# A change to a kernel

A Trainium2 kernel in Tile. Each change is traced through the code before it is run; then its result is given, and at the end why.

## The inputs

From the reference program:

~~~python
D_MODEL = 2048
BATCH = 1
SEQ = 256
DEPTH = 1
DA_HEADS = 4
DA_HD = 64
DA_W = DA_HEADS * 2 * DA_HD
SW_HEADS = 8
SW_KV = 2
SW_HD = 64
WINDOW = 128
SW_QW = SW_HEADS * SW_HD
SW_KW = SW_KV * SW_HD
MB_HEADS = 8
MB_HD = 64
MB_W = MB_HEADS * MB_HD
MB_BLOCK = 256
MB_TOPK = 3
MB_CHUNK = 32
Q_BLOCK = 128
N_BUCKETS = 32
MAX_DIST = 128
N_ATT_HEADS = DA_HEADS + SW_HEADS + MB_HEADS
N_BRANCH = 3
IN_W = 3 * DA_W + SW_QW + 2 * SW_KW + 3 * MB_W + N_BRANCH * D_MODEL
D_FF = 5632
CONV_W = 3
EPS = 1e-6
DEPTH_2 = 2
N_MIXERS = 2
GRID_W = 64
N_META = 16
NORM_EPS = 1e-6
ATTN_HEADS = 16
ATTN_KV_HEADS = 8
ATTN_GROUP = ATTN_HEADS // ATTN_KV_HEADS
ATTN_HEAD_DIM = 128
ATTN_WIDTH = ATTN_HEADS * ATTN_HEAD_DIM
ATTN_KV_WIDTH = ATTN_KV_HEADS * ATTN_HEAD_DIM
ATTN_IN = 2 * ATTN_WIDTH + 2 * ATTN_KV_WIDTH
ROPE_THETA = 10000.0
ROPE_AXIS_DIM = ATTN_HEAD_DIM // 2
GLA_HEADS = 4
GLA_KEY_DIM = D_MODEL // 2
GLA_VALUE_DIM = D_MODEL
GLA_HEAD_K = GLA_KEY_DIM // GLA_HEADS
def setup_inputs(seed=0):
    out = dict(first_inputs(seed))
    for name, value in second_inputs(seed + 1).items():
        if name != "x":
            out[name + "_2"] = value
    return out
def setup_inputs(seed=0):
    import zlib
    import numpy as np
    out = dict(_drawn_inputs(seed))
    spreads = {}
    factors = {'sinks': 4.641,
     'post_ffn_g': 3.465,
     'post_norm_2': 3.469,
     'attn_q_norm_2': 8.0,
     'attn_k_norm_2': 8.0,
     'gla_gk_bias_2': 2.671,
     'gla_o_norm_2': 6.124}
    for name, (base, spread) in spreads.items():
        noise = np.random.default_rng([zlib.crc32(name.encode()), seed]).standard_normal(out[name].shape)
        drawn = base * np.exp(spread * noise) if base else spread * noise
        out[name] = __import__('jax').numpy.asarray(drawn.astype(out[name].dtype))
    for name, factor in factors.items():
        out[name] = (out[name] * factor).astype(out[name].dtype)
    return out
~~~

## The kernel

This version passes the check below. Parts that the changes do not touch are left out, as marked.

~~~python
import math
from contextlib import ExitStack
import numpy as np
import concourse.bass as bass
import concourse.tile as tile
from concourse import mybir
F32 = mybir.dt.float32
F32R = mybir.dt.float32r
AF = mybir.ActivationFunctionType
ALU = mybir.AluOpType
AX = mybir.AxisListType
PSUM = bass.MemoryType.PSUM
DRAM = bass.MemoryType.DRAM
P = 128
D = 2048
S = 256
NM = 16
T2 = S + NM
DFF = 5632
EPS = 1e-6
NEG = -1e30
NT1 = [(0, 128), (128, 128)]
NT2 = [(0, 128), (128, 128), (256, 16)]
_COLS = [
# ... lines 25 to 29 left out
COL = {}
# ... lines 31 to 34 left out
NCOL = _n
class Net:
    def __init__(self, tc, ctx, d, out):
        self.tc, self.nc, self.d, self.out = tc, tc.nc, d, out
        self.const = ctx.enter_context(tc.tile_pool(name="const", bufs=1))
        self.wp = ctx.enter_context(tc.tile_pool(name="wp", bufs=1))
        self.gp = ctx.enter_context(tc.tile_pool(name="gp", bufs=1))
        self.sm = ctx.enter_context(tc.tile_pool(name="sm", bufs=1))
        self.dr = ctx.enter_context(tc.tile_pool(name="dr", bufs=1, space=DRAM))
        self.alt = 0
    def grp(self, T, name, dt=F32, n=4):
        return self.gp.tile([P, n, T], dt, tag="g", bufs=NG, name=name)
    def mm(self, name):
        return self.ps.tile([P, 512], F32, tag="mm", bufs=self.n_mm, name=name)
    def ms(self, name):
        return self.ps.tile([P, 512], F32, tag="ms", bufs=self.n_ms, name=name)
    def small(self, shape, name, bufs=2, dt=F32):
        return self.sm.tile(shape, dt, tag=name, bufs=bufs, name=name)
    def temp(self, shape, name, bufs=2, dt=F32):
        return self.tmp.tile(shape, dt, tag=name, bufs=bufs, name=name)
    def col(self, name, i=0):
        c = COL[name] + i
        return self.cols[:, c:c + 1]
    def colb(self, name, i, n, T):
        c = COL[name] + i
        return self.cols[:, c:c + n, None].to_broadcast([P, n, T])
    def copy(self, out, in_):
        self.alt ^= 1
        if self.alt:
            self.nc.scalar.activation(out, in_, AF.Copy)
        else:
            self.nc.vector.tensor_copy(out, in_)
    def wquad(self, w, g, q, ncols=512, kc=4):
        nc = self.nc
        raw = self.wp.tile([P, 4, 512], F32, tag="raw", bufs=RAWB, name="raw")
        nc.sync.dma_start(raw[:, :kc, :ncols], w[g, q].rearrange("p (k c) -> p k c", c=ncols))
        parts = []
        for j in range(0, kc, 2):
            wh = self.wp.tile([P, 2, 512], F32R, tag="wh", bufs=HLB, name="wh")
            wl = self.wp.tile([P, 2, 512], F32R, tag="wl", bufs=HLB, name="wl")
            r = raw[:, j:j + 2, :ncols]
            nc.scalar.activation(wh[:, :, :ncols], r, AF.Copy)
            nc.vector.tensor_sub(wl[:, :, :ncols], r, wh[:, :, :ncols].bitcast(F32))
            for i in range(2):
                parts.append((wh[:, i, :ncols], wl[:, i, :ncols]))
        return parts
    def gemm(self, w, g, KQ, ah, al, T, ncols=512, t0=0, name="mm", kc=4):
        nc = self.nc
        nch = (ncols + P - 1) // P
        per = 2 if T == S else 1
        tiles = [self.mm(f"{name}{i}") for i in range((nch + per - 1) // per)]
        for q in range(KQ):
            for j, (wh, wl) in enumerate(self.wquad(w, g, q, ncols, kc)):
                h, l = ah[q][:, j, t0:t0 + T], al[q][:, j, t0:t0 + T]
                first, last = (q == 0 and j == 0), (q == KQ - 1 and j == kc - 1)
                for c in range(nch):
                    m = min(P, ncols - c * P)
                    o = tiles[c // per][:m, (c % per) * T:(c % per) * T + T]
                    end = last and (c % per == per - 1 or c == nch - 1)
                    cs = slice(c * P, c * P + m)
                    nc.tensor.matmul(o, wh[:, cs], h, start=first and c % per == 0, stop=False, skip_group_check=True)
                    nc.tensor.matmul(o, wh[:, cs], l, start=False, stop=False, skip_group_check=True)
                    nc.tensor.matmul(o, wl[:, cs], h, start=False, stop=end, skip_group_check=True)
        out = []
        for i, t in enumerate(tiles):
            n = min(per, nch - i * per)
            out.append((t[:, :n * T].rearrange("p (c t) -> p c t", t=T), i * per, n))
        return out
    def gemm_tok(self, w, g, KQ, ah, al, name="mt"):
        nc = self.nc
        tiles = [self.mm(f"{name}{i}") for i in range(2)]
        for q in range(KQ):
            for j, (wh, wl) in enumerate(self.wquad(w, g, q)):
                first, last = (q == 0 and j == 0), (q == KQ - 1 and j == 3)
                for t in range(2):
                    h, l = ah[q][:, j, t * P:t * P + P], al[q][:, j, t * P:t * P + P]
                    nc.tensor.matmul(tiles[t], h, wh, start=first, stop=False)
                    nc.tensor.matmul(tiles[t], l, wh, start=False, stop=False)
                    nc.tensor.matmul(tiles[t], h, wl, start=False, stop=last)
        return tiles
    def rcols(self, sq, toks, inv_d, name="rc"):
        return self.rcols_n([sq], toks, inv_d, name)
    def rcols_n(self, sqs, toks, inv_d, name):
        nc = self.nc
        n = len(toks)
        pc = self.ms("pc")
        c = self.small([P, 16], name + "c")
        if toks[-1][1] < P:
            nc.vector.memset(c[:, :n * len(sqs)], 1.0)
        for i, sq in enumerate(sqs):
            for j, (t0, m) in enumerate(toks):
                nc.tensor.matmul(pc[:m, i * n + j:i * n + j + 1], sq[:, t0:t0 + m], self.ones[:, 0:1], start=True, stop=True)
        pv = pc[:, :n * len(sqs)].rearrange("p (i j) -> p i j", j=n)
        cv = c[:, :n * len(sqs)].rearrange("p (i j) -> p i j", j=n)
        full = n if toks[-1][1] == P else n - 1
        nc.vector.tensor_scalar(cv[:, :, :full], pv[:, :, :full], inv_d, EPS, op0=ALU.mult, op1=ALU.add)
        if full < n:
            m = toks[-1][1]
            nc.vector.tensor_scalar(cv[:m, :, full:], pv[:m, :, full:], inv_d, EPS, op0=ALU.mult, op1=ALU.add)
        r = self.small([P, 16], name)
        nc.gpsimd.tensor_tensor(r[:, :n * len(sqs)], c[:, :n * len(sqs)], self.mhalf[:, :n * len(sqs)], op=ALU.pow)
        return r
    def bcast(self, r, i0, toks, out):
        for j, (t0, m) in enumerate(toks):
            self.nc.tensor.matmul(out[:, t0:t0 + m], r[:m, i0 + j:i0 + j + 1].to_broadcast([m, P]), self.ident[:m, :m],
                                  start=True, stop=True)
    def rrow(self, sq, T, inv_d, name):
        toks = NT1 if T == S else NT2
        r = self.rcols(sq, toks, inv_d)
        pb = self.ms("pb")
        self.bcast(r, 0, toks, pb)
        R = self.small([P, T2], name, bufs=1)
        self.nc.vector.tensor_copy(R[:, :T], pb[:, :T])
        return R[:, :T], r
    def split(self, x, gname, gi, hi, lo, T, n=4):
        nc = self.nc
        for i in range(n):
            g = self.col(gname, gi + i)
            nc.scalar.activation(hi[:, i, :], x[:, i, :], AF.Copy, scale=g)
            nc.vector.scalar_tensor_tensor(lo[:, i, :], x[:, i, :], g, hi[:, i, :].bitcast(F32), op0=ALU.mult, op1=ALU.subtract)
    def sumsq(self, acc, x, T, first, n=4):
        nc = self.nc
        sq = self.grp(T, "sq")
        nc.scalar.activation(sq[:, :n, :T], x, AF.Square)
        for i in range(n):
            if first and i == 0:
                nc.vector.tensor_copy(acc, sq[:, 0, :T])
            else:
                nc.vector.tensor_add(acc, acc, sq[:, i, :T])
    def out_norm(self, w, KQ, yh, yl, T, gname, name):
        nc = self.nc
        acc = self.small([P, T2], "acc", bufs=2)[:, :T]
        zs = []
        for g in range(4):
            z = self.grp(T, f"{name}z{g}")
            zs.append(z)
            for b, (pv, c0, n) in enumerate(self.gemm(w, g, KQ, yh, yl, T, name=name)):
                sq = self.small([P, 2, T2], "sqz", bufs=1)
                nc.scalar.activation(sq[:, :n, :T], pv, AF.Square)
                for i in range(n):
                    nc.vector.tensor_scalar(z[:, c0 + i, :], pv[:, i, :], self.col(gname, g * 4 + c0 + i), None, op0=ALU.mult)
                for i in range(n):
                    if g == 0 and c0 + i == 0:
                        nc.vector.tensor_copy(acc, sq[:, 0, :T])
                    else:
                        nc.vector.tensor_add(acc, acc, sq[:, i, :T])
        R, _ = self.rrow(acc, T, 1.0 / D, "Rz")
        return zs, R
    def resid(self, zs, R, xs, T, gname, name):
        nc = self.nc
        hs, ls = [], []
        acc = self.small([P, T2], "acc", bufs=2)
        for g in range(4):
            z, x = zs[g], xs[g]
            hi, lo = self.grp(x.shape[2], f"{name}h{g}", F32R), self.grp(x.shape[2], f"{name}l{g}", F32R)
            step = 1 if g == 0 else 4
            for i in range(0, 4, step):
                zz = z[:, i:i + step, :T]
                nc.vector.tensor_mul(zz, zz, R[:, None, :].to_broadcast([P, step, T]))
                nc.vector.tensor_add(x[:, i:i + step, :T], x[:, i:i + step, :T], zz)
                for k in range(i, i + step):
                    gc = self.col(gname, g * 4 + k)
                    nc.scalar.activation(hi[:, k, :], x[:, k, :], AF.Copy, scale=gc)
                    nc.vector.scalar_tensor_tensor(lo[:, k, :], x[:, k, :], gc, hi[:, k, :].bitcast(F32), op0=ALU.mult, op1=ALU.subtract)
            self.sumsq(acc[:, :x.shape[2]], x, x.shape[2], g == 0)
            hs.append(hi)
            ls.append(lo)
        Rn, rc = self.rrow(acc[:, :xs[0].shape[2]], xs[0].shape[2], 1.0 / D, "Rn")
        return hs, ls, Rn, rc
    def evac(self, out, pv, R, n, T, scale=None):
        Rb = R[:, None, :T].to_broadcast([P, n, T])
        if scale is None:
            self.nc.vector.tensor_mul(out, pv, Rb)
        else:
            self.nc.vector.scalar_tensor_tensor(out, pv, scale, Rb, op0=ALU.mult, op1=ALU.mult)
    def consts(self):
        nc, d = self.nc, self.d
        self.cols = self.const.tile([P, NCOL], F32, name="cols")
        nc.gpsimd.dma_start(self.cols, d["cols"])
        self.ident = self.const.tile([P, P], F32, name="ident")
        nc.gpsimd.dma_start(self.ident, d["ident"])
        self.ones = self.const.tile([P, 1], F32, name="ones")
        nc.vector.memset(self.ones, 1.0)
        self.mhalf = self.const.tile([P, 16], F32, name="mhalf")
        nc.vector.memset(self.mhalf, -0.5)
    def bias_rows(self):
        nc, d = self.nc, self.d
        W = 384
        tab = self.gp.tile([32, 20], F32, tag="g", bufs=NG, name="tab")
        oh = self.gp.tile([32, W], F32, tag="g", bufs=NG, name="oh")
        mk = self.gp.tile([20, W], F32, tag="g", bufs=NG, name="mk")
# ... lines 226 to 228 left out
        pb = self.ms("pbias")
        nc.tensor.matmul(pb[:20, :W], tab, oh, start=True, stop=True)
        nc.vector.tensor_add(mk, mk, pb[:20, :W])
        rows = self.dr.tile([20, W], F32, name="rows")
        nc.gpsimd.dma_start(rows, mk)
        skew = self.dr.tile([20, P * (W + 1)], F32, name="skew")
# ... lines 235 to 237 left out
    def bias_tile(self, h0):
        W = 384
        t = self.grp(S, f"bias{h0}")
        sk = self.skew[h0:h0 + 4, :P * W].rearrange("h (p w) -> p h w", w=W)[:, :, P - 1:P - 1 + S]
        self.nc.gpsimd.dma_start(t, sk)
        return t
    def softmax4(self, maps, sinks=None):
        nc = self.nc
        E = self.temp([P, 4, 384], "E", bufs=2)
# ... lines 247 to 274 left out
    def scaled(self, E, ri, i):
        for t, sl in ((0, slice(0, 256)), (1, slice(256, 384))):
            c = 2 * i + t
            self.nc.vector.tensor_scalar(E[:, i, sl], E[:, i, sl], ri[:, c:c + 1], None, op0=ALU.mult)
    def pv(self, pr, v, out):
        nc = self.nc
        pt = self.ms("pt")
        nc.tensor.transpose(pt[:, 0:128], pr[:, 256:384], self.ident)
        nc.tensor.transpose(pt[:, 128:256], pr[:, 0:128], self.ident)
        nc.tensor.transpose(pt[:, 256:384], pr[:, 128:256], self.ident)
        pts = self.temp([P, 384], "pts", bufs=2)
        self.copy(pts, pt[:, :384])
        nc.tensor.matmul(out[:, 0:256], v[:, 0, :], pts[:, 0:256], start=True, stop=False)
        nc.tensor.matmul(out[:, 128:256], v[:, 1, :], pts[:, 256:384], start=False, stop=True)
    def to_parts(self, x, name, T=S):
        hi, lo = self.grp(T, name + "h", F32R), self.grp(T, name + "l", F32R)
        return hi, lo
    def put_parts(self, x, hi, lo):
        self.nc.scalar.activation(hi, x, AF.Copy)
        self.nc.vector.tensor_sub(lo, x, hi.bitcast(F32))
    def block1_mix(self):
        nc, d = self.nc, self.d
        w_in = d["w_in"]
        xs, ah, al = [], [], []
        acc = self.small([P, T2], "acc", bufs=2)
# ... lines 300 to 309 left out
        R, rc = self.rrow(acc[:, :S], S, 1.0 / D, "Rn")
# ... lines 311 to 327 left out
        nc.gpsimd.dma_start(snk, d["sinks"].partition_broadcast(P))
        def proj(gi, name, scale=None, ncols=512):
            t = self.grp(S, name)
            for pv, c0, n in self.gemm(w_in, gi, 4, ah, al, S, name=name) if ncols == 512 else \
                    self.gemm(d["w_in_b"], 0, 4, ah, al, S, ncols=ncols, name=name):
                self.evac(t[:, c0:c0 + n, :], pv, R, n, S, scale)
            return t
        def proj_tok(gi, name):
            v = self.gp.tile([P, 2, 512], F32, tag="g", bufs=NG, name=name)
            for t, pt in enumerate(self.gemm_tok(w_in, gi, 4, ah, al, name)):
                nc.vector.tensor_scalar(v[:, t, :], pt, rc[:, t:t + 1], None, op0=ALU.mult)
            return v
# ... lines 340 to 387 left out
        vb = self.gp.tile([P, 2, P], F32, tag="g", bufs=NG, name="vb")
# ... lines 389 to 394 left out
        qc, kc, vc = proj(4, "qc", 0.125), proj(5, "kc"), proj_tok(6, "vc")
# ... lines 396 to 402 left out
        for b, (w_o, yh, yl) in enumerate(((d["w_oa"], yah, yal), (d["w_ob"], ybh, ybl), (d["w_oc"], ych, ycl))):
            for g in range(4):
# ... lines 405 to 413 left out
                for pv, c0, n in self.gemm(w_o, g, 1, [yh], [yl], S, name="wo"):
                    thv, mv = th[:, c0:c0 + n, :], mix[g][:, c0:c0 + n, :]
                    dst = mv if b == 0 else thv
                    nc.vector.scalar_tensor_tensor(dst, thv, 1.0, pv, op0=ALU.add, op1=ALU.mult)
                    if b:
                        nc.vector.tensor_add(mv, mv, thv)
        mh, ml = [], []
        for g in range(4):
            hi, lo = self.grp(S, f"mh{g}", F32R), self.grp(S, f"ml{g}", F32R)
            nc.scalar.activation(hi, mix[g], AF.Copy, scale=0.5)
            nc.vector.scalar_tensor_tensor(lo, mix[g], 0.5, hi.bitcast(F32), op0=ALU.mult, op1=ALU.subtract)
            mh.append(hi)
            ml.append(lo)
        dump(self, "mix", mh, ml)
        zs, Rz = self.out_norm(d["w_out"], 4, mh, ml, S, "post_mix_g", "wout")
        xs = []
        for g in range(4):
            x = self.grp(S, f"xr{g}")
            nc.gpsimd.dma_start(x, d["x"][:, 4 * g:4 * g + 4, :])
            xs.append(x)
        return zs, Rz, xs
    def stash(self, xs, name):
        t = self.dr.tile([P, 16, xs[0].shape[2]], F32, name=name)
        for g in range(4):
            self.nc.gpsimd.dma_start(t[:, 4 * g:4 * g + 4, :], xs[g])
        return t
    def unstash(self, t, name, meta=None):
        xs = []
        T = t.shape[2]
        for g in range(4):
            x = self.grp(T if meta is None else T2, f"{name}{g}")
            self.nc.gpsimd.dma_start(x[:, :, :T], t[:, 4 * g:4 * g + 4, :])
            if meta is not None:
                self.nc.gpsimd.dma_start(x[:, :, T:], meta[:, 4 * g:4 * g + 4, :])
            xs.append(x)
        return xs
    def ffn(self, zs, Rz, xs):
        nc, d = self.nc, self.d
        ah, al, R, _ = self.resid(zs, Rz, xs, S, "pre_ffn_g", "f")
        dump(self, "x1", xs)
        x1 = self.stash(xs, "x1")
        fh, fl = [], []
        def conv(gi, c_base, name):
            u = self.temp([P, 4, S + 2], "u")
            nc.vector.memset(u[:, :, 0:2], 0.0)
            t = self.temp([P, 4, S], "cv", bufs=3)
            for pv, c0, n in self.gemm(d["w_up"], gi, 4, ah, al, S, name=name):
                self.evac(u[:, c0:c0 + n, 2:], pv, R, n, S)
                for c in range(c0, c0 + n):
                    k = c_base + c
                    nc.vector.tensor_scalar(t[:, c, :], u[:, c, 2:], self.col("conv_w2", k), self.col("conv_b", k),
                                            op0=ALU.mult, op1=ALU.add)
                    nc.vector.scalar_tensor_tensor(t[:, c, :], u[:, c, 1:S + 1], self.col("conv_w1", k), t[:, c, :],
                                                   op0=ALU.mult, op1=ALU.add)
                    nc.vector.scalar_tensor_tensor(t[:, c, :], u[:, c, 0:S], self.col("conv_w0", k), t[:, c, :],
                                                   op0=ALU.mult, op1=ALU.add)
            return t
        for i in range(11):
            gt = conv(2 * i, 4 * i, "gt")
            nc.scalar.activation(gt, gt, AF.Gelu_apprx_tanh)
            vl = conv(2 * i + 1, 44 + 4 * i, "vl")
            nc.vector.tensor_mul(gt, gt, vl)
            hi, lo = self.grp(S, f"fh{i}", F32R), self.grp(S, f"fl{i}", F32R)
            self.put_parts(gt, hi, lo)
            fh.append(hi)
            fl.append(lo)
        dump(self, "act", fh, fl)
        zs, Rz = self.out_norm(d["w_down"], 11, fh, fl, S, "post_ffn_g", "wdn")
        return zs, Rz, self.unstash(x1, "x1r", d["meta"])
    def attn2(self, zs, Rz, xs):
        nc, d = self.nc, self.d
        ah, al, R, _ = self.resid(zs, Rz, xs, S, "pre_norm0", "a")
        dump(self, "h0", xs)
        h0 = self.stash(xs, "h0")
        w = d["attn_w_in"]
        rope = self.grp(T2, "rope", n=2)
        nc.gpsimd.dma_start(rope, d["rope"])
        tabs = {}
        for n in ("q", "k"):
            t = self.temp([P, 2, T2], "rope" + n, bufs=1)
            nc.vector.tensor_scalar(t[:, 0], rope[:, 0], self.col(n + "_norm"), None, op0=ALU.mult)
            nc.vector.tensor_scalar(t[:, 1], rope[:, 1], self.col(n + "_norm_s"), None, op0=ALU.mult)
            tabs[n] = t
        def proj(gi, name):
            t = self.grp(T2, name)
            for pv, c0, n in self.gemm(w, gi, 4, ah, al, T2, name=name):
                self.evac(t[:, c0:c0 + n, :], pv, R, n, T2)
            return t
        def rotated(x, n, name):
            sq = self.grp(T2, name + "sq")
            nc.scalar.activation(sq, x, AF.Square)
            rot = self.grp(T2, name + "rot")
            for a, b in ((0, 32), (32, 0), (64, 96), (96, 64)):
                nc.gpsimd.dma_start(rot[a:a + 32], x[b:b + 32])
            t = tabs[n]
            nc.vector.tensor_mul(rot, rot, t[:, None, 1, :].to_broadcast([P, 4, T2]))
            nc.vector.tensor_mul(x, x, t[:, None, 0, :].to_broadcast([P, 4, T2]))
            nc.vector.tensor_add(x, x, rot)
            return sq
        ks, vs = [], []
# ... lines 514 to 523 left out
        vt = [self.gp.tile([P, 2, 512], F32, tag="g", bufs=NG, name=f"vt{t}") for t in range(3)]
        for i in range(2):
            v = proj(6 + i, f"v{i}")
            for t, (t0, m) in enumerate(NT2):
                pt = self.ms("pt")
                for c in range(4):
                    nc.tensor.transpose(pt[:m, c * P:(c + 1) * P], v[:, c, t0:t0 + m], self.ident)
                self.copy(vt[t][:m, i], pt[:m])
        os = []
        smeta = None
        for i in range(4):
            q = proj(i, f"q{i}")
            sq = rotated(q, "q", f"q{i}")
            rq = self.rcols_n([sq[:, c, :] for c in range(4)], NT1, 1.0 / P, "rq")
            qs = self.temp([P, 8], "qs")
            nc.vector.tensor_scalar(qs, rq[:, :8], P ** -0.5, None, op0=ALU.mult)
            if i % 2 == 0:
                smeta = self.ps.tile([P, 512], F32, tag="sm2", bufs=1, name="smeta")
            qm = self.temp([P, 2, 4 * NM], "qm")
            nc.vector.tensor_copy(qm[:, 0].rearrange("p (h t) -> p h t", h=4), q[:, :, S:T2])
            nc.vector.tensor_copy(qm[:, 1].rearrange("p (h t) -> p h t", h=4), sq[:, :, S:T2])
            for j in range(2):
                r0 = 64 * (i % 2) + 32 * j
                nc.tensor.matmul(smeta[r0:r0 + 32, 0:T2], qm[:, 0, 32 * j:32 * j + 32], ks[i // 2][:, 2 * (i % 2) + j, :],
                                 start=True, stop=True)
                nc.tensor.matmul(smeta[r0:r0 + 32, T2:T2 + 1], qm[:, 1, 32 * j:32 * j + 32], self.ones, start=True, stop=True)
            o = self.grp(T2, f"o{i}")
            os.append(o)
            for j in range(2):
                g = 2 * i + j
                k = ks[g // 4][:, g % 4, :]
                E = self.temp([P, 4, T2], "E")
# ... lines 556 to 590 left out
            E = self.temp([P, 4, T2], "E")
# ... lines 592 to 605 left out
            self.copy(pts[:16, 256:384], pt[:16, 256:384])
            po = self.ms("po")
            for a in range(4):
                g = 2 * (i - 1) + a
                cs = slice((g % 4) * P, (g % 4) * P + P)
                for b, (t0, m) in enumerate(NT2):
                    nc.tensor.matmul(po[:, 32 * a:32 * a + 32], vt[b][:m, g // 4, cs], pts[:m, b * P + 32 * a:b * P + 32 * a + 32],
                                     start=b == 0, stop=b == 2)
            for a in range(2):
                self.copy(os[i - 1 + a][:, :, S:T2], po[:, 64 * a:64 * a + 64].rearrange("p (h t) -> p h t", h=4))
        yh, yl = self.gated(os, w, 8, ah, al, R, T2)
        dump(self, "y0", yh, yl)
        zs, Rz = self.out_norm(d["attn_w_out"], 4, yh, yl, T2, "post_norm0", "wao")
        return zs, Rz, self.unstash(h0, "h0r")
    def gated(self, os, w, gi, ah, al, R, T):
        nc = self.nc
        yh, yl = [], []
        for i, o in enumerate(os):
            for pv, c0, n in self.gemm(w, gi + i, 4, ah, al, T, name="gate"):
                z = self.temp([P, n, T], "sz")
                s = self.temp([P, n, T], "ss", bufs=1)
                self.evac(z, pv, R, n, T)
                nc.scalar.activation(s, z, AF.Tanh, scale=0.5)
                nc.vector.scalar_tensor_tensor(s, s, 1.0, z, op0=ALU.add, op1=ALU.mult)
                ov = o[:, c0:c0 + n, :]
                nc.vector.scalar_tensor_tensor(ov, ov, 0.5, s, op0=ALU.mult, op1=ALU.mult)
            hi, lo = self.grp(T, f"yh{i}", F32R), self.grp(T, f"yl{i}", F32R)
            self.put_parts(o, hi, lo)
            yh.append(hi)
            yl.append(lo)
        return yh, yl
    def gla(self, zs, Rz, xs):
        nc, d = self.nc, self.d
        ah, al, R, _ = self.resid(zs, Rz, xs, T2, "pre_norm1", "g")
        dump(self, "h1", xs)
        h1 = self.stash([x[:, :, :S] for x in xs], "h1")
        w = d["gla_w_in"]
        tri = self.gp.tile([P, 6, P], F32, tag="g", bufs=NG, name="tri")
        nc.gpsimd.dma_start(tri, d["tri"])
        tri16 = self.temp([16, 16], "tri16", bufs=1)
        nc.gpsimd.dma_start(tri16, d["tri16"])
        le = self.temp([P, P], "le", bufs=1, dt=mybir.dt.int32)
        nc.gpsimd.dma_start(le, d["le"])
        up = self.gp.tile([33, 2, 512], F32, tag="g", bufs=NG, name="up0")
        up1 = self.gp.tile([33, 2, 512], F32, tag="g", bufs=NG, name="up1")
        ups = (up, up1)
        for i in range(2):
            nc.gpsimd.dma_start(ups[i], d["gk_up"][i].rearrange("r (a c) -> r a c", a=2))
        lr = self.temp([33, T2], "lr", bufs=1)
        nc.vector.memset(lr[32:33, :], 1.0)
        (pv, _, _), = self.gemm(d["gla_w_lr"], 0, 4, ah, al, T2, ncols=32, name="lr")
        nc.vector.tensor_mul(lr[0:32, :], pv[:32, 0, :], R[:32, :T2])
        def log_gate(i, t0, m, name):
            g = self.gp.tile([P, 2, 512], F32, tag="g", bufs=NG, name=name)
            e = self.gp.tile([P, 2, 512], F32, tag="g", bufs=NG, name=name + "e")
            for a in range(2):
                pz = self.ms("pz")
                nc.tensor.matmul(pz[:m], lr[:, t0:t0 + m], ups[i][:, a, :], start=True, stop=True)
                nc.scalar.activation(e[:m, a], pz[:m], AF.Abs)
                nc.vector.tensor_scalar(g[:m, a], pz[:m], 0.0, None, op0=ALU.min)
            nc.scalar.activation(e[:m], e[:m], AF.Exp, scale=-1.0)
            nc.scalar.activation(e[:m], e[:m], AF.Ln, bias=1.0)
            nc.vector.tensor_sub(g[:m], g[:m], e[:m])
            return g.rearrange("p a c -> p (a c)")
        gf = [log_gate(0, 0, P, "gf0"), log_gate(0, P, P, "gf1")]
        gm = log_gate(0, S, NM, "gm")
        gb = [log_gate(1, 0, P, "gb0"), log_gate(1, P, P, "gb1")]
        ks = []
        for i in range(2):
            t = self.grp(T2, f"k{i}")
            for pv, c0, n in self.gemm(w, 2 + i, 4, ah, al, T2, name="k"):
                self.evac(t[:, c0:c0 + n, :], pv, R, n, T2)
            ks.append(t)
        qs = []
        for i in range(2):
            t = self.grp(S, f"q{i}")
            for pv, c0, n in self.gemm(w, i, 4, ah, al, S, name="q"):
                self.evac(t[:, c0:c0 + n, :], pv, R, n, S, 1.0 / 16.0)
            qs.append(t)
        at = []
        for h in range(4):
# ... lines 687 to 711 left out
                def two(x, y, n):
                    v = x.rearrange("p (a t) -> p a t", a=n)
                    nc.vector.tensor_mul(v, v, y[:, None, :].to_broadcast([P, n, P]))
# ... lines 715 to 728 left out
            def two_chunks(out, kk, qq):
                for i, e in enumerate(dec):
                    nc.tensor.matmul(out, kk(e), qq(e), start=i == 0, stop=i == 1)
# ... lines 732 to 738 left out
            a0 = self.gp.tile([P, 3, S], F32, tag="g", bufs=NG, name=f"a{h}")
# ... lines 740 to 749 left out
        for h in range(4):
# ... lines 751 to 754 left out
            vts = self.gp.tile([P, 2, 512], F32, tag="g", bufs=NG, name=f"vt{h}")
# ... lines 756 to 762 left out
            a0, am = at[h]
            o = self.grp(S, f"o{h}")
            acc = self.small([P, T2], "acc", bufs=2)[:, :S]
            for b in range(2):
                po = self.ms("po")
                for c in range(2):
                    cs = slice((2 * b + c) * P, (2 * b + c + 1) * P)
                    ov = po[:, c * S:(c + 1) * S]
                    nc.tensor.matmul(ov, vt[0][:, cs], a0[:, 0, :], start=True, stop=False)
                    nc.tensor.matmul(ov, vt[1][:, cs], a0[:, 1, :], start=False, stop=False)
                    nc.tensor.matmul(ov, vt[2][:16, cs], am, start=False, stop=True)
                pov = po.rearrange("p (c t) -> p c t", c=2)
                sq = self.small([P, 2, T2], "sqz", bufs=1)
                nc.scalar.activation(sq[:, :, :S], pov, AF.Square)
                nc.vector.tensor_copy(o[:, 2 * b:2 * b + 2, :], pov)
                if b == 0:
                    nc.vector.tensor_add(acc, sq[:, 0, :S], sq[:, 1, :S])
                else:
                    nc.vector.tensor_add(acc, acc, sq[:, 0, :S])
                    nc.vector.tensor_add(acc, acc, sq[:, 1, :S])
            r = self.rcols(acc, NT1, 1.0 / 512)
            pb = self.ms("pb")
            self.bcast(r, 0, NT1, pb)
            for c in range(4):
                nc.vector.scalar_tensor_tensor(o[:, c, :], o[:, c, :], self.col("o_norm", c), pb[:, :S], op0=ALU.mult, op1=ALU.mult)
            os.append(o)
        yh, yl = self.gated(os, w, 8, ah, al, R, S)
        dump(self, "y1", yh, yl)
        zs, Rz = self.out_norm(d["gla_w_out"], 4, yh, yl, S, "post_norm1", "wgo")
        xs = self.unstash(h1, "h1r")
        for g in range(4):
            zz = zs[g]
            nc.vector.tensor_mul(zz, zz, Rz[:, None, :].to_broadcast([P, 4, S]))
            nc.vector.tensor_add(zz, zz, xs[g])
            nc.sync.dma_start(self.out[:, 4 * g:4 * g + 4, :], zz)
NG = 28
RAWB = 3
HLB = 3
DUMP = None
def dump(net, name, hi, lo=None):
    if DUMP is None or name not in DUMP:
        return
    hi = hi if isinstance(hi, list) else [hi]
    lo = lo if isinstance(lo, list) or lo is None else [lo]
    T = hi[0].shape[2]
    o = net.nc.dram_tensor("dump_" + name, [P, 4 * len(hi), T], F32, kind="ExternalOutput").ap()
    for g, h in enumerate(hi):
        t = net.sm.tile([P, 4, T], F32, tag="dump", bufs=1, name="dump")
        if lo is None:
            net.nc.vector.tensor_copy(t, h)
        else:
            net.nc.vector.tensor_add(t, h.bitcast(F32), lo[g].bitcast(F32))
        net.nc.sync.dma_start(o[:, 4 * g:4 * g + 4, :], t)
def body(ctx, tc, d, out):
    net = Net(tc, ctx, d, out)
    net.consts()
    with tc.tile_pool(name="ps", bufs=1, space=PSUM) as ps:
        net.ps, net.n_mm, net.n_ms = ps, 4, 4
        with tc.tile_pool(name="t1", bufs=1) as net.tmp:
            r = net.block1_mix()
        if STOP == 1:
            return
        with tc.tile_pool(name="t2", bufs=1) as net.tmp:
            r = net.ffn(*r)
    if STOP == 2:
        return
    with tc.tile_pool(name="ps2", bufs=1, space=PSUM) as ps:
        net.ps, net.n_mm, net.n_ms = ps, 4, 3
        with tc.tile_pool(name="t3", bufs=1) as net.tmp:
            r = net.attn2(*r)
        if STOP == 3:
            return
    with tc.tile_pool(name="ps3", bufs=1, space=PSUM) as ps:
        net.ps, net.n_mm, net.n_ms = ps, 4, 4
        with tc.tile_pool(name="t4", bufs=1) as net.tmp:
            net.gla(*r)
STOP = 0
def _groups(w, cols=512, kc=4):
    K, N = w.shape
    w = w.reshape(K // (P * kc), kc, P, N // cols, cols)
    return np.ascontiguousarray(w.transpose(3, 0, 2, 1, 4)).reshape(N // cols, K // (P * kc), P, kc * cols)
def _by_chunk(v):
    return np.asarray(v).reshape(-1, P).T
# ... lines 846 to 858 left out
    m["w_out"] = _groups(a["w_out"][0])
    wu = _groups(a["w_up"][0])
    m["w_up"] = np.ascontiguousarray(wu.reshape(2, 11, *wu.shape[1:]).swapaxes(0, 1)).reshape(wu.shape)
    m["w_down"] = _groups(a["w_down"][0])
# ... lines 863 to 879 left out
    m["attn_w_in"] = _groups(a["attn_w_in_2"][0])
    m["attn_w_out"] = _groups(a["attn_w_out_2"][0])
    wg = a["gla_w_in_2"][0]
    m["gla_w_in"] = _groups(wg[:, :6144])
    m["gla_w_lr"] = _groups(wg[:, 6144:], 32)
    m["gla_w_out"] = _groups(a["gla_w_out_2"][0])
# ... lines 886 to 918 left out
def build(m):
    import concourse.bacc as bacc
    nc = bacc.Bacc("TRN2", target_bir_lowering=False, num_devices=1)
    d = {}
    for name, v in m.items():
        d[name] = nc.dram_tensor(f"in_{name}_dram", v.shape, mybir.dt.from_np(v.dtype), kind="ExternalInput").ap()
    out = nc.dram_tensor("out_0_dram", (P, 16, S), F32, kind="ExternalOutput").ap()
    with tile.TileContext(nc) as tc, ExitStack() as ctx:
        body(ctx, tc, d, out)
    return nc
def kernel(**inputs):
    from concourse.bass_utils import run_bass_kernel_spmd as _run
    m = _layout(inputs)
    nc = build(m)
    r = _run(nc, [{f"in_{k}_dram": v for k, v in m.items()}], core_ids=[0])
    y = r.results[0]["out_0_dram"]
    return np.ascontiguousarray(y.transpose(1, 0, 2).reshape(D, S).T)[None]
~~~

## The check

Each version is built for the chip and then run in the instruction-level simulator with its race detector on. The run must end, and the outputs must be finite and agree with the reference within bounds. A version can fail by a data race, a semaphore race, a deadlock, NaN or inf, wrong values, a read of memory that it has not written, or a refusal by the build. The simulator fills memory that was never written with NaN and refuses most reads of bytes that still belong to an earlier tile. Tile gives a tile its slot at its first write; tiles of one tag take their slots in the order in which the code first writes them, while other ready work may be reordered; a deadlock over slots is found when the kernel is built.

## Change 1, to the kernel above

~~~diff
--- before.py
+++ after.py
@@ -42,12 +42,13 @@
         self.sm = ctx.enter_context(tc.tile_pool(name="sm", bufs=1))
         self.dr = ctx.enter_context(tc.tile_pool(name="dr", bufs=1, space=DRAM))
         self.alt = 0
+        self.pre = {}
     def grp(self, T, name, dt=F32, n=4):
         return self.gp.tile([P, n, T], dt, tag="g", bufs=NG, name=name)
     def mm(self, name):
-        return self.ps.tile([P, 512], F32, tag="mm", bufs=self.n_mm, name=name)
+        return self.ps.tile([P, 512], F32, tag="mm", bufs=MMB, name=name)
     def ms(self, name):
-        return self.ps.tile([P, 512], F32, tag="ms", bufs=self.n_ms, name=name)
+        return self.ps.tile([P, 512], F32, tag="ms", bufs=8 - MMB, name=name)
     def small(self, shape, name, bufs=2, dt=F32):
         return self.sm.tile(shape, dt, tag=name, bufs=bufs, name=name)
     def temp(self, shape, name, bufs=2, dt=F32):
@@ -65,6 +66,11 @@
         else:
             self.nc.vector.tensor_copy(out, in_)
     def wquad(self, w, g, q, ncols=512, kc=4):
+        if (w.name, g, q) in self.pre:
+            return self.pre.pop((w.name, g, q))
+        with self.tc.high_priority(offset=PRI):
+            return self.wquad_(w, g, q, ncols, kc)
+    def wquad_(self, w, g, q, ncols, kc):
         nc = self.nc
         raw = self.wp.tile([P, 4, 512], F32, tag="raw", bufs=RAWB, name="raw")
         nc.sync.dma_start(raw[:, :kc, :ncols], w[g, q].rearrange("p (k c) -> p k c", c=ncols))
@@ -78,6 +84,9 @@
             for i in range(2):
                 parts.append((wh[:, i, :ncols], wl[:, i, :ncols]))
         return parts
+    def ahead(self, w, g, n):
+        for q in range(n):
+            self.pre[w.name, g, q] = self.wquad_(w, g, q, 512, 4)
     def gemm(self, w, g, KQ, ah, al, T, ncols=512, t0=0, name="mm", kc=4):
         nc = self.nc
         nch = (ncols + P - 1) // P
@@ -114,25 +123,31 @@
         return tiles
     def rcols(self, sq, toks, inv_d, name="rc"):
         return self.rcols_n([sq], toks, inv_d, name)
+    def colsum(self, pc, sq, toks, first, last, i=0):
+        n = len(toks)
+        for j, (t0, m) in enumerate(toks):
+            self.nc.tensor.matmul(pc[:m, i * n + j:i * n + j + 1], sq[:, t0:t0 + m], self.ones[:, 0:1],
+                                  start=first and i == 0 and j == 0, stop=last, skip_group_check=True)
     def rcols_n(self, sqs, toks, inv_d, name):
+        pc = self.ms("pc")
+        for i, sq in enumerate(sqs):
+            self.colsum(pc, sq, toks, True, True, i)
+        return self.rpow(pc, len(sqs), toks, inv_d, name)
+    def rpow(self, pc, k, toks, inv_d, name):
         nc = self.nc
         n = len(toks)
-        pc = self.ms("pc")
         c = self.small([P, 16], name + "c")
-        if toks[-1][1] < P:
-            nc.vector.memset(c[:, :n * len(sqs)], 1.0)
-        for i, sq in enumerate(sqs):
-            for j, (t0, m) in enumerate(toks):
-                nc.tensor.matmul(pc[:m, i * n + j:i * n + j + 1], sq[:, t0:t0 + m], self.ones[:, 0:1], start=True, stop=True)
-        pv = pc[:, :n * len(sqs)].rearrange("p (i j) -> p i j", j=n)
-        cv = c[:, :n * len(sqs)].rearrange("p (i j) -> p i j", j=n)
         full = n if toks[-1][1] == P else n - 1
+        if full < n:
+            nc.vector.memset(c[:, :n * k], 1.0)
+        pv = pc[:, :n * k].rearrange("p (i j) -> p i j", j=n)
+        cv = c[:, :n * k].rearrange("p (i j) -> p i j", j=n)
         nc.vector.tensor_scalar(cv[:, :, :full], pv[:, :, :full], inv_d, EPS, op0=ALU.mult, op1=ALU.add)
         if full < n:
             m = toks[-1][1]
             nc.vector.tensor_scalar(cv[:m, :, full:], pv[:m, :, full:], inv_d, EPS, op0=ALU.mult, op1=ALU.add)
         r = self.small([P, 16], name)
-        nc.gpsimd.tensor_tensor(r[:, :n * len(sqs)], c[:, :n * len(sqs)], self.mhalf[:, :n * len(sqs)], op=ALU.pow)
+        nc.gpsimd.tensor_tensor(r[:, :n * k], c[:, :n * k], self.mhalf[:, :n * k], op=ALU.pow)
         return r
     def bcast(self, r, i0, toks, out):
         for j, (t0, m) in enumerate(toks):
@@ -157,49 +172,64 @@
         sq = self.grp(T, "sq")
         nc.scalar.activation(sq[:, :n, :T], x, AF.Square)
         for i in range(n):
-            if first and i == 0:
-                nc.vector.tensor_copy(acc, sq[:, 0, :T])
-            else:
-                nc.vector.tensor_add(acc, acc, sq[:, i, :T])
-    def out_norm(self, w, KQ, yh, yl, T, gname, name):
-        nc = self.nc
+            if first and i == 1:
+                nc.gpsimd.tensor_add(acc, sq[:, 0, :T], sq[:, 1, :T])
+            elif not first or i:
+                nc.gpsimd.tensor_add(acc, acc, sq[:, i, :T])
+    def out_norm(self, w, KQ, yh, yl, T, gname, name, nxt):
+        nc = self.nc
+        toks = NT1 if T == S else NT2
         acc = self.small([P, T2], "acc", bufs=2)[:, :T]
         zs = []
         for g in range(4):
             z = self.grp(T, f"{name}z{g}")
             zs.append(z)
-            for b, (pv, c0, n) in enumerate(self.gemm(w, g, KQ, yh, yl, T, name=name)):
-                sq = self.small([P, 2, T2], "sqz", bufs=1)
-                nc.scalar.activation(sq[:, :n, :T], pv, AF.Square)
+            if g == 3:
+                stat = self.ms("stat")
+                self.colsum(stat, acc, toks, True, False)
+            tiles = self.gemm(w, g, KQ, yh, yl, T, name=name)
+            for b, (pv, c0, n) in enumerate(tiles):
+                sq = self.small([P, 2, T2], "sqz", bufs=2)
                 for i in range(n):
-                    nc.vector.tensor_scalar(z[:, c0 + i, :], pv[:, i, :], self.col(gname, g * 4 + c0 + i), None, op0=ALU.mult)
-                for i in range(n):
-                    if g == 0 and c0 + i == 0:
+                    nc.scalar.activation(sq[:, i, :T], pv[:, i, :], AF.Square)
+                    if g == 3:
+                        self.colsum(stat, sq[:, i, :T], toks, False, c0 + i == 3)
+                    elif g == 0 and c0 + i == 0:
                         nc.vector.tensor_copy(acc, sq[:, 0, :T])
                     else:
                         nc.vector.tensor_add(acc, acc, sq[:, i, :T])
-        R, _ = self.rrow(acc, T, 1.0 / D, "Rz")
-        return zs, R
-    def resid(self, zs, R, xs, T, gname, name):
+                for i in range(n):
+                    nc.vector.tensor_scalar(z[:, c0 + i, :], pv[:, i, :], self.col(gname, g * 4 + c0 + i), None, op0=ALU.mult)
+        if nxt is not None:
+            self.ahead(*nxt)
+        r = self.rpow(stat, 1, toks, 1.0 / D, "rc")
+        pb = self.ms("pb")
+        self.bcast(r, 0, toks, pb)
+        return zs, pb
+    def resid(self, zs, pb, xs, T, gname, name):
         nc = self.nc
         hs, ls = [], []
-        acc = self.small([P, T2], "acc", bufs=2)
+        T1 = xs[0].shape[2]
+        acc = self.small([P, T2], "acc", bufs=2)[:, :T1]
+        R = self.small([P, T2], "Rz", bufs=1)[:, :T]
+        nc.scalar.activation(R, pb[:, :T], AF.Copy)
         for g in range(4):
             z, x = zs[g], xs[g]
-            hi, lo = self.grp(x.shape[2], f"{name}h{g}", F32R), self.grp(x.shape[2], f"{name}l{g}", F32R)
+            hi, lo = self.grp(T1, f"{name}h{g}", F32R), self.grp(T1, f"{name}l{g}", F32R)
             step = 1 if g == 0 else 4
             for i in range(0, 4, step):
                 zz = z[:, i:i + step, :T]
-                nc.vector.tensor_mul(zz, zz, R[:, None, :].to_broadcast([P, step, T]))
+                nc.vector.tensor_mul(zz, zz, (R if g else pb[:, :T])[:, None, :].to_broadcast([P, step, T]))
                 nc.vector.tensor_add(x[:, i:i + step, :T], x[:, i:i + step, :T], zz)
                 for k in range(i, i + step):
                     gc = self.col(gname, g * 4 + k)
                     nc.scalar.activation(hi[:, k, :], x[:, k, :], AF.Copy, scale=gc)
                     nc.vector.scalar_tensor_tensor(lo[:, k, :], x[:, k, :], gc, hi[:, k, :].bitcast(F32), op0=ALU.mult, op1=ALU.subtract)
-            self.sumsq(acc[:, :x.shape[2]], x, x.shape[2], g == 0)
             hs.append(hi)
             ls.append(lo)
-        Rn, rc = self.rrow(acc[:, :xs[0].shape[2]], xs[0].shape[2], 1.0 / D, "Rn")
+        for g in range(4):
+            self.sumsq(acc, xs[g], T1, g == 0)
+        Rn, rc = self.rrow(acc, T1, 1.0 / D, "Rn")
         return hs, ls, Rn, rc
     def evac(self, out, pv, R, n, T, scale=None):
         Rb = R[:, None, :T].to_broadcast([P, n, T])
@@ -425,13 +455,9 @@
             mh.append(hi)
             ml.append(lo)
         dump(self, "mix", mh, ml)
-        zs, Rz = self.out_norm(d["w_out"], 4, mh, ml, S, "post_mix_g", "wout")
-        xs = []
-        for g in range(4):
-            x = self.grp(S, f"xr{g}")
-            nc.gpsimd.dma_start(x, d["x"][:, 4 * g:4 * g + 4, :])
-            xs.append(x)
-        return zs, Rz, xs
+        xs = self.unstash(d["x"], "xr")
+        zs, pb = self.out_norm(d["w_out"], 4, mh, ml, S, "post_mix_g", "wout", (d["w_up"], 0, 2))
+        return zs, pb, xs
     def stash(self, xs, name):
         t = self.dr.tile([P, 16, xs[0].shape[2]], F32, name=name)
         for g in range(4):
@@ -447,9 +473,9 @@
                 self.nc.gpsimd.dma_start(x[:, :, T:], meta[:, 4 * g:4 * g + 4, :])
             xs.append(x)
         return xs
-    def ffn(self, zs, Rz, xs):
+    def ffn(self, zs, pb, xs):
         nc, d = self.nc, self.d
-        ah, al, R, _ = self.resid(zs, Rz, xs, S, "pre_ffn_g", "f")
+        ah, al, R, _ = self.resid(zs, pb, xs, S, "pre_ffn_g", "f")
         dump(self, "x1", xs)
         x1 = self.stash(xs, "x1")
         fh, fl = [], []
@@ -478,11 +504,12 @@
             fh.append(hi)
             fl.append(lo)
         dump(self, "act", fh, fl)
-        zs, Rz = self.out_norm(d["w_down"], 11, fh, fl, S, "post_ffn_g", "wdn")
-        return zs, Rz, self.unstash(x1, "x1r", d["meta"])
-    def attn2(self, zs, Rz, xs):
+        xs = self.unstash(x1, "x1r", d["meta"])
+        zs, pb = self.out_norm(d["w_down"], 11, fh, fl, S, "post_ffn_g", "wdn", (d["attn_w_in"], 4, 2))
+        return zs, pb, xs
+    def attn2(self, zs, pb, xs):
         nc, d = self.nc, self.d
-        ah, al, R, _ = self.resid(zs, Rz, xs, S, "pre_norm0", "a")
+        ah, al, R, _ = self.resid(zs, pb, xs, S, "pre_norm0", "a")
         dump(self, "h0", xs)
         h0 = self.stash(xs, "h0")
         w = d["attn_w_in"]
@@ -538,7 +565,7 @@
             qs = self.temp([P, 8], "qs")
             nc.vector.tensor_scalar(qs, rq[:, :8], P ** -0.5, None, op0=ALU.mult)
             if i % 2 == 0:
-                smeta = self.ps.tile([P, 512], F32, tag="sm2", bufs=1, name="smeta")
+                smeta = self.ms("smeta")
             qm = self.temp([P, 2, 4 * NM], "qm")
             nc.vector.tensor_copy(qm[:, 0].rearrange("p (h t) -> p h t", h=4), q[:, :, S:T2])
             nc.vector.tensor_copy(qm[:, 1].rearrange("p (h t) -> p h t", h=4), sq[:, :, S:T2])
@@ -615,8 +642,9 @@
                 self.copy(os[i - 1 + a][:, :, S:T2], po[:, 64 * a:64 * a + 64].rearrange("p (h t) -> p h t", h=4))
         yh, yl = self.gated(os, w, 8, ah, al, R, T2)
         dump(self, "y0", yh, yl)
-        zs, Rz = self.out_norm(d["attn_w_out"], 4, yh, yl, T2, "post_norm0", "wao")
-        return zs, Rz, self.unstash(h0, "h0r")
+        xs = self.unstash(h0, "h0r")
+        zs, pb = self.out_norm(d["attn_w_out"], 4, yh, yl, T2, "post_norm0", "wao", (d["gla_w_in"], 2, 2))
+        return zs, pb, xs
     def gated(self, os, w, gi, ah, al, R, T):
         nc = self.nc
         yh, yl = [], []
@@ -634,9 +662,9 @@
             yh.append(hi)
             yl.append(lo)
         return yh, yl
-    def gla(self, zs, Rz, xs):
+    def gla(self, zs, pb, xs):
         nc, d = self.nc, self.d
-        ah, al, R, _ = self.resid(zs, Rz, xs, T2, "pre_norm1", "g")
+        ah, al, R, _ = self.resid(zs, pb, xs, T2, "pre_norm1", "g")
         dump(self, "h1", xs)
         h1 = self.stash([x[:, :, :S] for x in xs], "h1")
         w = d["gla_w_in"]
@@ -772,7 +800,7 @@
                     nc.tensor.matmul(ov, vt[1][:, cs], a0[:, 1, :], start=False, stop=False)
                     nc.tensor.matmul(ov, vt[2][:16, cs], am, start=False, stop=True)
                 pov = po.rearrange("p (c t) -> p c t", c=2)
-                sq = self.small([P, 2, T2], "sqz", bufs=1)
+                sq = self.small([P, 2, T2], "sqz", bufs=2)
                 nc.scalar.activation(sq[:, :, :S], pov, AF.Square)
                 nc.vector.tensor_copy(o[:, 2 * b:2 * b + 2, :], pov)
                 if b == 0:
@@ -788,14 +816,17 @@
             os.append(o)
         yh, yl = self.gated(os, w, 8, ah, al, R, S)
         dump(self, "y1", yh, yl)
-        zs, Rz = self.out_norm(d["gla_w_out"], 4, yh, yl, S, "post_norm1", "wgo")
         xs = self.unstash(h1, "h1r")
+        zs, pb = self.out_norm(d["gla_w_out"], 4, yh, yl, S, "post_norm1", "wgo", None)
         for g in range(4):
             zz = zs[g]
-            nc.vector.tensor_mul(zz, zz, Rz[:, None, :].to_broadcast([P, 4, S]))
+            nc.vector.tensor_mul(zz, zz, pb[:, None, :S].to_broadcast([P, 4, S]))
             nc.vector.tensor_add(zz, zz, xs[g])
             nc.sync.dma_start(self.out[:, 4 * g:4 * g + 4, :], zz)
 NG = 28
+MMB = 4
+PRI = 400
+TLS = True
 RAWB = 3
 HLB = 3
 DUMP = None
@@ -816,24 +847,19 @@
 def body(ctx, tc, d, out):
     net = Net(tc, ctx, d, out)
     net.consts()
-    with tc.tile_pool(name="ps", bufs=1, space=PSUM) as ps:
-        net.ps, net.n_mm, net.n_ms = ps, 4, 4
+    with tc.tile_pool(name="ps", bufs=1, space=PSUM) as net.ps:
         with tc.tile_pool(name="t1", bufs=1) as net.tmp:
             r = net.block1_mix()
         if STOP == 1:
             return
         with tc.tile_pool(name="t2", bufs=1) as net.tmp:
             r = net.ffn(*r)
-    if STOP == 2:
-        return
-    with tc.tile_pool(name="ps2", bufs=1, space=PSUM) as ps:
-        net.ps, net.n_mm, net.n_ms = ps, 4, 3
+        if STOP == 2:
+            return
         with tc.tile_pool(name="t3", bufs=1) as net.tmp:
             r = net.attn2(*r)
         if STOP == 3:
             return
-    with tc.tile_pool(name="ps3", bufs=1, space=PSUM) as ps:
-        net.ps, net.n_mm, net.n_ms = ps, 4, 4
         with tc.tile_pool(name="t4", bufs=1) as net.tmp:
             net.gla(*r)
 STOP = 0
@@ -923,7 +949,7 @@
     for name, v in m.items():
         d[name] = nc.dram_tensor(f"in_{name}_dram", v.shape, mybir.dt.from_np(v.dtype), kind="ExternalInput").ap()
     out = nc.dram_tensor("out_0_dram", (P, 16, S), F32, kind="ExternalOutput").ap()
-    with tile.TileContext(nc) as tc, ExitStack() as ctx:
+    with tile.TileContext(nc, schedule_with_timeline_sim=TLS) as tc, ExitStack() as ctx:
         body(ctx, tc, d, out)
     return nc
 def kernel(**inputs):
~~~

### Trace

1. The diff, hunk by hunk.
 - `__init__` gains `self.pre`. `mm` and `ms` take `MMB` = 4 and `8 - MMB` = 4 banks.
 - `wquad` pops from `self.pre` or calls `wquad_` under high priority. `ahead` calls `wquad_` for n quads and stores the parts.
 - `rcols_n` is split into `colsum` (PE, one PSUM tile) and `rpow` (vector, gpsimd).
 - `sumsq` adds on gpsimd.
 - `out_norm` puts group 3's statistics in PSUM tile `stat`, raises `sqz` to 2 buffers, calls `ahead(*nxt)` and returns PSUM tile `pb`.
 - `resid` reads `pb` for g = 0 and an SBUF copy `R` afterwards. Its `sumsq` calls move behind the loop.
 - `unstash` moves before `out_norm` in four places, which affects tag "g" (28 slots).
 - `smeta` moves to tag "ms". One PSUM pool replaces three. `TLS` selects a scheduling mode.

2. PSUM space: 4 "mm" + 4 "ms" tiles of 128 × 512 fp32, one 2 KiB bank each, make 8 banks. The old attn2 pool was 4 + 3 + 1 = 8. It fits.

3. `colsum`: does one start flag suffice for several columns? `start=first and i == 0 and j == 0`, and j = 0 has m = 128, so all four quadrants of the bank have their bits cleared. By the Trainium skill's PSUM page, a later matmul without the flag overwrites where the bit is clear and adds where it is set. Column j = 1 therefore overwrites on its first write. For `stat`, `acc` comes first (`True, False`), then four `sq` slices with `False`, which add to the same columns. With NT2, column 2 covers 16 partitions on every write. `skip_group_check=True` is given. The sum is acc over groups 0–2 plus four chunks of group 3, which is complete.

4. `rpow`: with NT2, `memset(c[:, :n * k], 1.0)` precedes the partial writes, so gpsimd's `pow` reads only written bytes. It reads SBUF only.

5. `sumsq` on gpsimd: i = 0 is skipped when `first`, and i = 1 writes `acc` from both chunks. `acc` is written before it is read, and its operands lie in SBUF. The `sumsq` calls in block1_mix lie among lines left out.

6. `resid`: `(R if g else pb[:, :T])` gives the vector multiply one PSUM input beside SBUF `zz`. One PSUM input is legal. `bcast` writes `pb[:, :T]` for every token range, so every byte read is written.

7. Tag "g" in ffn: is there a slot cycle? `fh` and `fl` hold 22. The unstash adds 4 (26), z0 and z1 make 28, and z2 finds none free. A slot comes back when group 3's matmuls read `fh[0]` for the last time. Group 3 needs two "mm" tiles: groups 0 and 1 are evacuated, group 2 holds two unevacuated, so 2 + 2 = 4 fit. The preceding `colsum(stat, acc)` needs group 2's squares, which go to `sqz` and `acc`, not to z2. The z2 write waits while other ready work proceeds. Group 3 then frees fh/fl slots for z2 and z3. It is tight at exactly 28, but there is no cycle.

8. `ahead` with n = 2: `wquad_` runs `for j in range(0, kc, 2)`, so each quad makes two `wh` and two `wl`. Two quads make 4 of each, and `HLB = 3`. The fourth `wh` must therefore wait for the first to be released, that is, for the matmuls that read it. `raw` uses 2 of 3.

9. In block1 → ffn: does the wait for `wh` 4 resolve? The consumer is `conv(0)`, group 0 of `w_up`, the first gemm after `resid`. The first matmuls use `wh` 1, which depend on `ah` from `resid`. `resid` uses no `wh`. Scalar work of `resid` is ready independently of the blocked `wh` 4 write and may go ahead of it. The first pair is read, slot 1 is released, and `wh` 4 gets it. The wait resolves.

10. ffn → attn2: the target is `attn_w_in` group 4. Printed gemms there are `proj(6 + i)`, `proj(i)` and the gates from 8. The key projections are in lines 514–523, left out, and precede the others. No printed line puts another gemm in front.

11. attn2 → gla: the target is `(d["gla_w_in"], 2, 2)`. Which gemm comes first in `gla`? After `resid` stands `(pv, _, _), = self.gemm(d["gla_w_lr"], 0, 4, ah, al, T2, ncols=32, name="lr")`. Only after it and the gates comes `self.gemm(w, 2 + i, 4, ...)`, which pops the stored parts. The lr key is not in `self.pre`, so its `wquad` makes new `wh`/`wl` tiles.

12. The slots run by hand. `wh` 1, 2, 3 (gla_w_in q0 first half, q0 second half, q1 first half) fill the three slots. `wh` 4 (q1 second half) waits for `wh` 1. The lr gemm's first tile is `wh` 5, which by tag order is first written after `wh` 4.
 - `wh` 1 is released after the k gemm's matmuls on it.
 - The k gemm's first matmul first-writes its "mm" tile, and the lr gemm's "mm" tile precedes it in that tag.
 - The lr "mm" tile is first written by `nc.tensor.matmul(o, wh[:, cs], h, ...)` with `wh` 5.

13. Could reordering break the circle, with k's matmuls issued before lr's? Four "mm" banks would be enough for k's four tiles, but tiles of one tag are first written in code order, so k's "mm" tile cannot go before lr's. High priority on `wquad` does not help either: the lr write has no slot at any priority. So `wh` 4 → `wh` 1's release → k matmul → lr's "mm" write → `wh` 5 → `wh` 4 closes into a cycle. A smaller quad for lr changes nothing, because `ncols=32` still takes whole slots.

14. Remaining places. `smeta` in "ms" holds one of four banks over two i trips, leaving three as before. `sqz` grows by 2 × 272 × 4 = 2176 bytes per partition. The last `out_norm` has `nxt` None, and `pb[:, None, :S]` is the single PSUM input there. Whether the access pattern offers `.name` is not shown; nothing printed speaks against it.

15. Weighing: the arithmetic of the statistics and the bank use hold. The one fault found is the prefetch of four `wh` tiles into three slots ahead of a different gemm that needs the same tag. It does not depend on the schedule, and it would be found while the kernel is built. The forecast is a deadlock over slots in `gla`.

Verdict before the run: it deadlocks (chance of passing: 7 in 100).

### Result

The version deadlocked.

~~~text
DeadlockException: Deadlock detected!
Tile raw_20476 (needed by I-20477, InstDMACopy from kernel.py::76) is waiting for a slot of tag 'raw' (without tag= or offset=, a tile's tag is its name) of pool 'wp' (bufs=3); all of that tag's slots are held by raw_20294, raw_20432, raw_20454.
Tile wh_20300 (needed by I-20302, InstActivation from kernel.py::82) is waiting for a slot of tag 'wh' (without tag= or offset=, a tile's tag is its name) of pool 'wp' (bufs=3); all of that tag's slots are held by wh_20286, wh_20290, wh_20296.
If the tiles on a line above must be live at the same time, raise bufs= for their tag or give some of them another tag.
  line 958, in kernel: nc = build(m)
  line 952, in build: with tile.TileContext(nc, schedule_with_timeline_sim=TLS) as tc, ExitStack() as ctx:
~~~

## Trying a fix

Steps 11 to 13 found it: wh_20300 is their fourth `wh`, held out by wh_20286, wh_20290 and wh_20296. raw_20432, raw_20454 and the waiting raw_20476 belong to lr quads 0 to 2. The prefetch must name `gla_w_lr`, the first consumer, with its 32 columns.

~~~diff
--- before.py
+++ after.py
@@ -85,7 +85,7 @@
                 parts.append((wh[:, i, :ncols], wl[:, i, :ncols]))
         return parts
-    def ahead(self, w, g, n):
+    def ahead(self, w, g, n, ncols=512):
         for q in range(n):
-            self.pre[w.name, g, q] = self.wquad_(w, g, q, 512, 4)
+            self.pre[w.name, g, q] = self.wquad_(w, g, q, ncols, 4)
     def gemm(self, w, g, KQ, ah, al, T, ncols=512, t0=0, name="mm", kc=4):
         nc = self.nc
@@ -644,5 +644,5 @@
         dump(self, "y0", yh, yl)
         xs = self.unstash(h0, "h0r")
-        zs, pb = self.out_norm(d["attn_w_out"], 4, yh, yl, T2, "post_norm0", "wao", (d["gla_w_in"], 2, 2))
+        zs, pb = self.out_norm(d["attn_w_out"], 4, yh, yl, T2, "post_norm0", "wao", (d["gla_w_lr"], 0, 2, 32))
         return zs, pb, xs
     def gated(self, os, w, gi, ah, al, R, T):
~~~

The lr gemm pops both stored quads, so its first matmuls release the first `wh` and `wl`, and the fourth of each gets a slot. The three `raw` slots then turn over. The key projections fetch their own weights afterwards. No tile or byte is added. The remaining risk is a fault later in `gla`, among left-out lines or in the new statistics, which the failed build never reached; that is the lesser likelihood. Chance of passing: 84 in 100.

The patched version passed the check.

The run confirms that the fault is gone and that the statistics hold in the simulator; the patched version was not run on a chip. The patch cures the fault and gives up the early load of two `gla_w_in` quads for two narrower lr quads. "The prefetch must name `gla_w_lr`" is too strong: one quad, or the first key gemm moved ahead of lr, would also break the circle.

## Why change 1 failed

The rule comes from the code and the check's stated slot order: tiles of one tag, "mm" included, are first written in code order, so tiles loaded ahead may fill or outnumber their tag's slots only if the next gemm to draw on the tag is the one that reads them. Filling them is enough: with just three `wh` tiles ahead, lr's first `wh` would have no slot either.

Before the change `wquad` made each quad's `wh` and `wl` directly before the matmuls of the same gemm. Order of first write and order of reading were the same, so three slots were enough.

The `raw` line follows from that circle: the second prefetched quad's `raw` tile cannot be let go until the fourth `wh` and `wl` are written from it, and two lr quads fill the other slots.

On a chip. The build stops while the instructions are being ordered, so no program exists and nothing reaches a chip.

The trace in hindsight. The forecast of the trace was right, and by the real cause. Steps 8, 11, 12 and 13 decided it. The recount agrees: 2 × 2 = 4 against 3, 22 + 4 + 2 = 28 in step 7, 2 × 272 × 4 = 2176 in step 14. The trace counted `raw` only for the prefetch, as 2 of 3 in step 8, and did not foresee that tag filling.

Step 10 rested on left-out key projections. The patched version leaves that prefetch alone and passes, which settles it along with step 7's tight 28 slots. It also settles `.name` in step 14, since the build got as far as ordering the instructions.

To carry over. When weight tiles are loaded ahead of their gemm and fill or outnumber their tag's slots, check that the very next gemm drawing on that tag is the one that consumes them, for every prefetch target.
